# A change to a kernel

A Trainium2 kernel in Tile for eight cores. Each change is traced through the code before it is run; then its result is given, and at the end why.

## The inputs

From the reference program:

~~~python
D_MODEL = 2048
BATCH = 1
SEQ = 256
DEPTH = 4
GRID_W = 64
CTX_LEN = 256
N_MIXERS = 3
D_BRANCH = D_MODEL
NORM_EPS = 1e-6
FOURIER_GROUPS = 8
HEAD_DIM = 64
N_HEADS = D_BRANCH // HEAD_DIM
N_KV_HEADS = 4
GQA_GROUP = N_HEADS // N_KV_HEADS
WINDOW = 128
BLOCK = 128
BAND = 3 * BLOCK
ROPE_BASE = 10000.0
ATTN_SCALE = HEAD_DIM ** -0.5
NEG_INF = -1e30
ATTN_IN = (N_HEADS + 2 * N_KV_HEADS) * HEAD_DIM + D_BRANCH
CONV_WIDTH = 31
N_FOURIER_LAYERS = (DEPTH + 2) // 3
N_ATTN_LAYERS = (DEPTH + 1) // 3
N_CONV_LAYERS = DEPTH // 3
kernel_name = 'hybrid_fourier_window_conformer_dit'
_drawn_inputs = setup_float32
def setup_float32(seed: int = 0) -> dict:
    key = jax.random.key(0)
    ks = jax.random.split(key, 20)
    f32 = jnp.float32
    def nrm(k, shape, s):
        return jax.random.normal(k, shape, f32) * s
    d, e = D_MODEL, D_BRANCH
    return {
        'x': nrm(ks[0], (BATCH, SEQ, d), 1.0),
        'c': nrm(ks[1], (BATCH, d), 1.0),
        'ctx': nrm(ks[2], (BATCH, CTX_LEN, d), 1.0),
        'c_ctx': nrm(ks[3], (d,), 1.0),
        'norm_g': 1.0 + nrm(ks[4], (DEPTH, d), 0.05),
        'ada_w': nrm(ks[5], (DEPTH, d, 3 * d), 0.5 * d ** -0.5),
        'ada_b': nrm(ks[6], (DEPTH, 3 * d), 0.02),
        'four_w_in': nrm(ks[7], (N_FOURIER_LAYERS, d, 2 * e), d ** -0.5),
        'four_w_out': nrm(ks[8], (N_FOURIER_LAYERS, e, d), e ** -0.5),
        'attn_w_in': nrm(ks[9], (N_ATTN_LAYERS, d, ATTN_IN), d ** -0.5),
        'attn_sink': nrm(ks[10], (N_ATTN_LAYERS, N_HEADS), 0.5),
        'attn_w_out': nrm(ks[11], (N_ATTN_LAYERS, e, d), e ** -0.5),
        'conv_w_in': nrm(ks[12], (N_CONV_LAYERS, d, 3 * e), d ** -0.5),
        'conv_dw_w': nrm(ks[13], (N_CONV_LAYERS, CONV_WIDTH, e), CONV_WIDTH ** -0.5),
        'conv_dw_b': nrm(ks[14], (N_CONV_LAYERS, e), 0.02),
        'conv_ln_g': 1.0 + nrm(ks[15], (N_CONV_LAYERS, e), 0.05),
        'conv_ln_b': nrm(ks[16], (N_CONV_LAYERS, e), 0.02),
        'conv_w_out': nrm(ks[17], (N_CONV_LAYERS, e, d), e ** -0.5),
        'final_g': 1.0 + nrm(ks[18], (d,), 0.05),
    }
def setup_float32(seed=0):
    import zlib
    import numpy as np
    out = dict(_drawn_inputs(seed))
    spreads = {}
    factors = {'ctx': 4.026,
     'norm_g': 3.09,
     'ada_b': 2.86,
     'attn_sink': 64.0,
     'conv_dw_b': 8.0,
     'conv_ln_g': 7.604,
     'conv_ln_b': 25.312}
    for name, (base, spread) in spreads.items():
        noise = np.random.default_rng([zlib.crc32(name.encode()), seed]).standard_normal(out[name].shape)
        drawn = base * np.exp(spread * noise) if base else spread * noise
        out[name] = __import__('jax').numpy.asarray(drawn.astype(out[name].dtype))
    for name, factor in factors.items():
        out[name] = (out[name] * factor).astype(out[name].dtype)
    return out
def setup_inputs():
    return {k: jnp.asarray(v).astype(jnp.bfloat16) for k, v in setup_float32(0).items()}
~~~

## The kernel

This version passes the check below. Parts that the changes do not touch are left out, as marked.

~~~python
import numpy as np
import ml_dtypes
import concourse.bass as bass
from concourse import mybir
BF = mybir.dt.bfloat16
F32 = mybir.dt.float32
FR = mybir.dt.float32r
AF = mybir.ActivationFunctionType
ALU = mybir.AluOpType
AX = mybir.AxisListType
G = [list(range(8))]
D = 2048
T = 256
EPS = 1e-6
def input_shard_spec():
    return {}
def _consts():
    eye = np.eye(128)
# ... lines 19 to 61 left out
def kernel(tc, ins, outs):
    nc = tc.nc
    v, act, gp, pe, sp = nc.vector, nc.scalar, nc.gpsimd, nc.tensor, nc.sync
# ... lines 65 to 81 left out
    ):
        def psa(shape=(128, 512), dt=F32):
            return ppa.tile(list(shape), dt, name="psa", tag="psa")
        def psb(shape=(128, 512), dt=F32):
            return ppb.tile(list(shape), dt, name="psb", tag="psb")
        def pso(shape=(128, 512), dt=F32):
            return ppo.tile(list(shape), dt, name="pso", tag="pso")
        def gt(name, shape, dt=BF):
# ... lines 90 to 99 left out
        XG0 = [full(XGx, T), full(XGc, T)]
        XG1 = [full(XGx, 258), full(XGc, 258)]
        XG2 = XG3 = halves(XGx, 130)
        YG0 = [full(YGx, T), full(YGc, T)]
        YG1 = YG2 = YG3 = halves(YGx, 128)
        OG = [YGc[:, h * 2048 : (h + 1) * 2048].rearrange("p (r f) -> p r f", r=8) for h in range(2)]
# ... lines 106 to 110 left out
        SS0 = stat("ss0", 4)
        SS1 = [stat(f"ss1{s}", 2) for s in range(2)]
        SS2 = [stat(f"ss2{h}", 1) for h in range(2)]
        ST2 = [stat(f"st2{h}", 2) for h in range(2)]
        SS3 = [stat(f"ss3{h}", 1) for h in range(2)]
        SSF = [stat(f"ssf{h}", 1) for h in range(2)]
# ... lines 117 to 121 left out
        ):
            free_sems = list(cc.sems)
            def send(dst, src, pat):
                s = free_sems.pop(0)
                inc = cc.remote_dma_broadcast_einops(dst, src[:], remote_sem=s, repeat=pat)
                cc.wait_inc(s, inc, acquire=[dst])
            PK = "R p k f -> S p (R k) f"
            PM = "R p f -> S p R f"
            cb = per.tile([128, 384], BF, name="cb")
            cf = per.tile([128, 258], FR, name="cf")
            cst = per.tile([128, 1024], FR, name="cst")
# ... lines 133 to 139 stand in the diff
            sink_bf = per.tile([128, 4], BF, name="sink_bf")
            gb_bf = per.tile([128, T], BF, name="gb_bf")
            fg_bf = per.tile([128, T], BF, name="fg_bf")
            xtok = [per.tile([128, 2, T], BF, name="xtokx"), per.tile([128, 2, T], BF, name="xtokc")]
            def off(base=0, w=256):
                return bass.ds(pid * w + base, w)
            def cols(ap, **kw):
                return ap.rearrange("a (k c) -> a k c", c=128)
            warm = per.tile([128, 1], F32, name="warm")
            v.memset(warm[:], 0.0)
            act.activation(warm[:], warm[:], AF.Silu)
# ... lines 151 to 166 stand in the diff
                    tc.add_manual_dep(i, chain[-lag], SYNC, reason="few weight pieces in the DMA rings at a time")
                chain.append(i.name)
            def load(name, w, base, pieces=4):
                t = wp.tile([128, 16, 256], BF, name=name, tag="w")
                src = w.rearrange("(k p) c -> p k c", p=128)
                n = 16 // pieces
                for i in range(pieces):
                    paced(name, t[:, i * n : (i + 1) * n, :], src[:, i * n : (i + 1) * n, off(base)])
# ... lines 175 to 186 stand in the diff
            paced("cst", cst[:].bitcast(F32), cs_d[:, :])
            load("wo0", ins["four_w_out"][0], 0)
            load_ada(0, "gt")
            load_ada(1, "sc")
            load_ada(1, "sh")
            wkv = per.tile([128, 16, 128], BF, name="wkv")
            asrc = ins["attn_w_in"][0].rearrange("(k p) c -> p k c", p=128)
            kvo = (pid // 2) * 64
            for i in range(2):
                for j in range(2):
                    kk = slice(j * 8, j * 8 + 8)
                    paced("wkv", wkv[:, kk, i * 64 : i * 64 + 64], asrc[:, kk, bass.ds(kvo + 2048 + 256 * i, 64)])
            load("wq1", ins["attn_w_in"][0], 0)
            paced("ropet", ropet[:].bitcast(F32), rope_d[:, :])
            load("wz1", ins["attn_w_in"][0], 2560)
            sp.dma_start(out=sink_bf[:], in_=ins["attn_sink"][0][bass.ds(pid * 4, 4)].partition_broadcast(128))
# ... lines 203 to 208 stand in the diff
            load("wz2", ins["conv_w_in"][0], 2 * D)
            load_ada(2, "gt")
            load_ada(3, "sc")
            load_ada(3, "sh")
            load("wo2", ins["conv_w_out"][0], 0)
# ... lines 214 to 228 left out
            shp = per.tile([128, 16, 32], BF, name="shp")
# ... lines 230 to 232 left out
            v.memset(csil[:], 0.0)
            v.memset(shp[:], 0.0)
            v.memset(gpad[:], 0.0)
            vc = per.tile([128, 40], F32, name="vc")
            pt = psb((128, 32), BF)
# ... lines 238 to 266 stand in the diff
                for k in range(16):
                    j = k % 4
                    pe.matmul(pr[32 * j : 32 * j + 32, :], stat_cols[:, k, :], w[:, k, :], start=(k < 4), stop=(k >= 12),
                              tile_position=(0, 32 * j))
                rows = sb.tile([128, 256], FR, name="rows", bufs=4)
                if ev == "v":
                    v.tensor_copy(rows[:], pr[:])
                else:
                    act.copy(rows[:], pr[:])
                return rows
            def row_cols(rows):
                pc = psb((128, 2, 2))
                for h in range(2):
                    pe.matmul(pc[:, h, :], rows[:, h * 128 : (h + 1) * 128], SEL, start=True, stop=True)
                return pc
            def ada_rows(l, w, ev="v"):
                return row_product(csil, units[f"{w}{l}"], ev)
            def ada_fin(l, w, rows):
# ... lines 285 to 287 left out
                bias = scb1[:, l, :] if w == "sc" else AB[:, l, j, :]
                for s in range(2):
# ... lines 290 to 292 left out
                    if w == "sc":
                        v.tensor_tensor(out=t[:, s, :], in0=t[:, s, :], in1=NG[:, l, :], op=ALU.mult)
                ada[(w, l)] = t
            HALF = [slice(0, 128), slice(128, 256)]
            ALL = slice(0, T)
            def stat_cols(dst, sq, h):
# ... lines 299 to 326 stand in the diff
                p = pso((128, n * 128))
                for i, cv in enumerate(colvals):
                    v.tensor_scalar(out=dgt[:, i * 128 : (i + 1) * 128], in0=EYEF, scalar1=cv, scalar2=scale[i], op0=ALU.mult, op1=ALU.mult)
                pe.matmul(p[:], ones_r[:], dgt[:, 0 : n * 128], start=True, stop=True)
                return p
            def rstd_bc(ss, n, dst, w=None):
                w = rms_cols(ss, n) if w is None else w
                p = bcast([w[:, i : i + 1] for i in range(n)], [1.0 / 16] * n)
                act.copy(dst, p[:])
            def proj(wt, b, xg, n):
                p = psa((128, n))
                for k in range(16):
                    pe.matmul(p[:], wt[:, k, b * 128 : (b + 1) * 128], xg[:, k, 0:n], start=(k == 0), stop=(k == 15))
                return p
            def bias_of(p, col, half=False):
                bt = sb.tile([128, 1], F32, name="bt", bufs=16)
                v.reduce_sum(out=bt[:], in_=p[:, col : col + 2], axis=AX.X)
# ... lines 344 to 350 stand in the diff
                p = psa()
                for dk in range(2):
                    pe.matmul(p[:], u[:, dk, tb * 128 : (tb + 1) * 128], CS[:, dk, :], start=(dk == 0), stop=(dk == 1))
                v.tensor_copy(uc[:, tb, :], p[:, 0:256])
                act.mul(us[:, tb, :], p[:, 256:512], -1.0)
# ... lines 356 to 367 left out
            def msg(n):
                t = sb.tile([128, 2 * 258], BF, name="msg", tag="msg", bufs=6)
                return t[:, 0 : 2 * n].rearrange("p (k f) -> p k f", k=2)
# ... lines 371 to 374 left out
            def shift_cols(l, s, xm, n):
                sh = ada[("sh", l)][:, s, :]
# ... lines 377 to 386 left out
            def squares(s, tok):
                n = tok.stop - tok.start
                if n == T:
                    sq = sb.tile([128, 2, T], F32, name="sq", tag="xa")[:].bitcast(FR)
                else:
                    sq = sb.tile([128, 2, n], FR, name="sq")[:]
                act.activation(sq, xT[s][:, :, tok], AF.Square)
                return sq
            dg = per.tile([128, 31, 2, 128], BF, name="dg")
            def taps(a, b, eng):
                for i in range(a, b):
                    if eng is v:
# ... lines 399 to 424 stand in the diff
                sz0.append(act_tile(f"sz0{s}", "sz"))
                uc0.append(act_tile(f"uc0{s}", "uc"))
                us0.append(act_tile(f"us0{s}", "us"))
# ... lines 428 to 437 stand in the diff
            for s in range(2):
                sh = ada[("sh", 0)][:, s, :]
                v.tensor_copy(shm[:, :, s], sh)
                v.tensor_tensor(out=shm[:, :, 2 + s], in0=sh, in1=shm[:, :, s], op=ALU.subtract)
# ... lines 442 to 476 stand in the diff
            ada_fin(1, "sc", r1)
            pre = [pre_x(0, s) for s in range(2)]
            ada_fin(1, "sh", r2)
            xm1 = [msg(258), msg(258)]
            for s in range(2):
                shift_cols(1, s, xm1[s], T)
            def out_block(l, s, wo, yg, tok, pre, xm, b):
# ... lines 484 to 486 left out
                return lambda: (
                    v.scalar_tensor_tensor(out=xm[:, b, 0:n], in0=p[:], scalar=ga[:, b : b + 1], in1=xa[:, b, tok], op0=ALU.mult, op1=ALU.add),
                    v.scalar_tensor_tensor(out=xT[s][:, b, tok], in0=p[:], scalar=ada[("gt", l)][:, s, b : b + 1],
                                           in1=xT[s][:, b, tok], op0=ALU.mult, op1=ALU.add),
                )[0]
            wo0 = units["wo0"]
# ... lines 493 to 499 stand in the diff
            for h in range(2):
                stat_cols(ssm[:, h : h + 1], sq, h)
# ... lines 502 to 525 stand in the diff
            V = per.tile([128, 4, 64], BF, name="V")
            def qproj(b):
                p = proj(units["wq1"], b, XG1[0], 258)
                bt = bias_of(p, T)
                t = scaled(p, rs1[:, 0, :])
# ... lines 531 to 534 left out
            def qrope(b, t1):
                p = psb((128, T))
                pe.matmul(p[:], ROT, qb[:, b, :], start=True, stop=True)
                t2 = sb.tile([128, T], F32, name="t2")
                v.tensor_tensor(out=t2[:], in0=p[:], in1=SIN, op=ALU.mult)
                v.tensor_tensor(out=qr[:, b, :], in0=t1[:], in1=t2[:], op=ALU.add)
            tq0 = qproj(0)
            t1 = sb.tile([64, T], FR, name="t1k", bufs=1)
            t2 = sb.tile([64, T], FR, name="t2k", bufs=1)
            gp.tensor_tensor(out=t1[:], in0=kvb[0:64, 0:256], in1=COS[0:64], op=ALU.mult)
# ... lines 545 to 556 stand in the diff
                p = proj(units["wz1"], b, XG1[0], 258)
                bt = bias_of(p, T)
                hb = sb.tile([128, 1], F32, name="hb", bufs=4)
                v.tensor_scalar(out=hb[:], in0=bt[:], scalar1=0.5, scalar2=None, op0=ALU.mult)
                t = scaled(p, rs1[:, 0, :])
                th = sb.tile([128, T], F32, name="thz", tag="t1")
                act.activation(th[:], t[:], AF.Tanh, bias=hb[:], scale=0.5)
# ... lines 564 to 577 stand in the diff
            es = per.tile([128, 8], F32, name="es")
            den = per.tile([128, 8], F32, name="den")
            rcp = per.tile([128, 8], F32, name="rcp")
# ... lines 581 to 596 stand in the diff
                for c in range(4):
                    pe.transpose(pt[:, c, :], Ps[u][:, c * 128 : (c + 1) * 128], eye)
                PT = sb.tile([128, 4, 128], BF, name="PT", bufs=3)
                if u % 2 == 0:
                    v.tensor_copy(PT[:], pt[:])
                else:
                    act.copy(PT[:], pt[:])
                PTs[u] = PT
            def pvm(u):
                for c in range(4):
                    pe.matmul(po[:, u, :], PTs[u][:, c, :], V[:, c, :], start=(c == 0), stop=(c == 3))
# ... lines 608 to 617 left out
            def ytr(q, ob):
                pt = psb((128, 2, 128), BF)
                for blk in range(2):
                    pe.transpose(pt[:, blk, :], ob[:, 2 * blk : 2 * blk + 2, :].rearrange("p a d -> p (a d)"), eye)
# ... lines 622 to 665 stand in the diff
                for b in range(2):
                    out_block(l, 0, wo, YG[0], HALF[0], pre, xms[0], b)()
                send(XG[0], xms[0], PK)
                sqa = squares(0, HALF[0])
                out_block(l, 0, wo, YG[1], HALF[1], pre, xms[1], 0)()
                stat_send(SS[0], sqa)
# ... lines 672 to 698 stand in the diff
                        bg[b] = sb.tile([128, 1], F32, name="hb", bufs=4)
                        v.tensor_scalar(out=bg[b][:], in0=bias_of(p, 128)[:], scalar1=0.5, scalar2=None, op0=ALU.mult)
                    t = scaled(p, rs2[:, h, :])
                    th = sb.tile([128, 128], F32, name="th", bufs=4)
                    act.activation(th[:], t[:], AF.Tanh, bias=bg[b][:], scale=0.5)
# ... lines 704 to 722 left out
            def conv(h, bs=(0, 1)):
                for b in bs:
                    p = psa((128, 128))
                    for k in range(31):
                        pe.matmul(p[:], dg[:, k, b, :], gpad[:, b, k + h * 128 : k + h * 128 + 128], start=(k == 0), stop=(k == 30))
                    act.activation(yb[:, b, HALF[h]], p[:], AF.Identity, bias=DWB[:, b : b + 1])
                    act.activation(ysq[:, b, HALF[h]], p[:], AF.Square, bias=DWB[:, b : b + 1])
# ... lines 730 to 734 left out
            def ln_cols(h):
                tot = sb.tile([128, 2], F32, name="lt")
                nmean = sb.tile([128, 1], F32, name="nmean")
                e1 = sb.tile([128, 1], F32, name="e1")
                ve = sb.tile([128, 1], F32, name="lve")
# ... lines 740 to 755 stand in the diff
                    sl = sb.tile([128, 128], F32, name="lns")
                    v.tensor_tensor(out=e[:], in0=yb[:, b, HALF[h]].bitcast(F32), in1=p[:, 0:128], op=ALU.mult)
                    v.tensor_tensor(out=f[:], in0=e[:], in1=p[:, 128:256], op=ALU.add)
# ... lines 759 to 773 stand in the diff
            rg = ada_rows(2, "gt", "a")
            r1 = ada_rows(3, "sc", "a")
            r2 = ada_rows(3, "sh", "a")
            cv = ln_cols(1)
            ln_apply(1, cv)
# ... lines 779 to 785 stand in the diff
            uc3 = act_tile("uc3", "uc")
            us3 = act_tile("us3", "us")
            b3 = {}
            def ev3(p, nm, fn, dst, h, b):
                if h == 0:
# ... lines 791 to 806 stand in the diff
            rows = ada_rows(3, "gt")
            xp = psb((128, 2, T))
            for h in range(2):
                for k in range(2):
                    pe.transpose(xp[:, h, k * 128 : (k + 1) * 128], xT[0][:, k, HALF[h]], EYEF)
# ... lines 812 to 817 left out
            four_y(uc3, us3, sz3, HALF[1], ymF[1])
            send(YG3[1], ymF[1], PK)
            pg = psb((128, T))
            pe.matmul(pg[:], SELB, rows[:], start=True, stop=True)
# ... lines 822 to 847 stand in the diff
~~~

## The check

Each version is built for the chip and then run in the instruction-level simulator with its race detector on. The run must end, and the outputs must be finite and agree with the reference within bounds. A version can fail by a data race, a semaphore race, a deadlock, NaN or inf, wrong values, a read of memory that it has not written, or a refusal by the build. The simulator fills memory that was never written with NaN and refuses most reads of bytes that still belong to an earlier tile. Tile gives a tile its slot at its first write; tiles of one tag take their slots in the order in which the code first writes them, while other ready work may be reordered; a deadlock over slots is found when the kernel is built.

## Change 1, to the kernel above

~~~diff
--- before.py
+++ after.py
@@ -133,7 +133,8 @@
             ropet = per.tile([128, 896], FR, name="ropet")
             eye = cb[:, 0:128]
             vec = per.tile([32, 128], BF, name="vec")
-            vecb = per.tile([38, 128], BF, name="vecb")
+            veca = per.tile([32, 128], BF, name="veca")
+            vecb = per.tile([6, 128], BF, name="vecb")
             vec2 = per.tile([62, 128], BF, name="vec2")
             sinkb = per.tile([128, 4], F32, name="sinkb")
             nsink = per.tile([128, 4], F32, name="nsink")
@@ -151,16 +152,18 @@
             sp.dma_start(out=vec[0:16, :], in_=ins["c"][0].rearrange("(k c) -> k c", c=128))
             sp.dma_start(out=cb[:], in_=bf_d[:, :])
             sp.dma_start(out=vec[16:32, :], in_=ins["c_ctx"].rearrange("(k c) -> k c", c=128))
-            sp.dma_start(out=xtok[0][:], in_=ins["x"][0].rearrange("(b p) f -> p b f", p=128)[:, :, off()])
-            act.dma_start(out=xtok[1][:], in_=ins["ctx"][0].rearrange("(b p) f -> p b f", p=128)[:, :, off()])
+            gp.dma_start(out=veca[0:8, :], in_=cols(ins["norm_g"][:, off()]))
+            gp.dma_start(out=veca[8:32, :], in_=cols(ins["ada_b"].rearrange("l (j f) -> (l j) f", j=3)[:, off()]))
             gp.dma_start(out=vec2[:], in_=ins["conv_dw_w"][0][:, off()].rearrange("t (k c) -> t k c", c=128))
             units = {}
             chain = []
             SYNC = mybir.DependencyInfo(mybir.DependencyClass.Sync, mybir.DependencyReason.DATA)
             pieces_of = {}
+            lags = [4]
             def hold(unit, piece, inst):
                 tc.add_manual_dep(pieces_of[unit][piece], inst.ins.name, SYNC, reason="the exchange goes ahead of this weight piece")
-            def paced(unit, dst, src, lag=4):
+            def paced(unit, dst, src):
+                lag = lags[0]
                 i = sp.dma_start(out=dst, in_=src).ins
                 pieces_of.setdefault(unit, []).append(i)
                 if len(chain) >= lag:
@@ -175,12 +178,12 @@
                 units[name] = t
             def load_ada(l, w):
                 load(f"{w}{l}", ins["ada_w"][l], {"sh": 0, "sc": 1, "gt": 2}[w] * D)
-            gp.dma_start(out=vecb[0:8, :], in_=cols(ins["norm_g"][:, off()]))
-            gp.dma_start(out=vecb[8:32, :], in_=cols(ins["ada_b"].rearrange("l (j f) -> (l j) f", j=3)[:, off()]))
             load_ada(0, "sc")
+            sp.dma_start(out=xtok[0][:], in_=ins["x"][0].rearrange("(b p) f -> p b f", p=128)[:, :, off()])
             act.dma_start(out=cf[:].bitcast(F32), in_=f_d[:, :])
+            sp.dma_start(out=xtok[1][:], in_=ins["ctx"][0].rearrange("(b p) f -> p b f", p=128)[:, :, off()])
             for i, nm in enumerate(["conv_dw_b", "conv_ln_g", "conv_ln_b"]):
-                gp.dma_start(out=vecb[32 + 2 * i : 34 + 2 * i, :], in_=ins[nm][0][off()].rearrange("(k c) -> k c", c=128))
+                gp.dma_start(out=vecb[2 * i : 2 * i + 2, :], in_=ins[nm][0][off()].rearrange("(k c) -> k c", c=128))
             load("wu0", ins["four_w_in"][0], 0)
             load_ada(0, "sh")
             load("wz0", ins["four_w_in"][0], D)
@@ -203,6 +206,7 @@
             load_ada(1, "gt")
             load_ada(2, "sc")
             load_ada(2, "sh")
+            lags[0] = 3
             load("wo1", ins["attn_w_out"][0], 0)
             load("wg2", ins["conv_w_in"][0], D)
             load("wa2", ins["conv_w_in"][0], 0)
@@ -238,29 +242,29 @@
             pe.transpose(pt[:], vec[:], eye[0:32, 0:32])
             cs32 = per.tile([128, 32], F32, name="cs32")
             act.activation(cs32[:], pt[:], AF.Silu)
-            dwc = per.tile([128, 62], F32, name="dwc")
-            pt2 = psb((128, 62), BF)
-            pe.transpose(pt2[:], vec2[:], eye[0:62, 0:62])
             for i in range(2):
                 hi, src = csil[:, :, i], cs32[:, 16 * i : 16 * i + 16]
                 v.tensor_copy(hi, src)
                 v.tensor_tensor(out=csil[:, :, 2 + i], in0=src, in1=hi, op=ALU.subtract)
-            xT = [per.tile([128, 2, T], F32, name="xTx"), per.tile([128, 2, T], F32, name="xTc")]
-            for s in range(2):
-                pt = psa((128, 2, T), BF)
-                for k in range(2):
-                    for b in range(2):
-                        pe.transpose(pt[:, k, b * 128 : (b + 1) * 128], xtok[s][:, b, k * 128 : (k + 1) * 128], eye)
-                v.tensor_copy(xT[s][:], pt[:])
-            v.tensor_scalar(out=dwc[:], in0=pt2[:], scalar1=0.5, scalar2=None, op0=ALU.mult)
-            pt = psb((128, 38), BF)
-            pe.transpose(pt[:], vecb[:], eye[0:38, 0:38])
-            v.tensor_copy(vc[:, 0:38], pt[:])
+            pt = psb((128, 32), BF)
+            pe.transpose(pt[:], veca[:], eye[0:32, 0:32])
+            v.tensor_copy(vc[:, 0:32], pt[:])
             NG = vc[:, 0:8].rearrange("p (l k) -> p l k", l=4)
             AB = vc[:, 8:32].rearrange("p (l j k) -> p l j k", l=4, j=3)
             DWB, LNG, LNB = vc[:, 32:34], vc[:, 34:36], vc[:, 36:38]
             scb1 = per.tile([128, 4, 2], F32, name="scb1")
             v.tensor_scalar(out=scb1[:], in0=AB[:, :, 1, :], scalar1=1.0, scalar2=None, op0=ALU.add)
+            dwc = per.tile([128, 62], F32, name="dwc")
+            pt = psb((128, 62), BF)
+            pe.transpose(pt[:], vec2[:], eye[0:62, 0:62])
+            v.tensor_scalar(out=dwc[:], in0=pt[:], scalar1=0.5, scalar2=None, op0=ALU.mult)
+            xT = [per.tile([128, 2, T], F32, name="xTx"), per.tile([128, 2, T], F32, name="xTc")]
+            def stream_in(s):
+                pt = psa((128, 2, T), BF)
+                for k in range(2):
+                    for b in range(2):
+                        pe.transpose(pt[:, k, b * 128 : (b + 1) * 128], xtok[s][:, b, k * 128 : (k + 1) * 128], eye)
+                return lambda: v.tensor_copy(xT[s][:], pt[:])
             ada = {}
             def row_product(stat_cols, w, ev):
                 pr = psb((128, 256))
@@ -299,28 +303,44 @@
                 p = psb((128, 2))
                 for k in range(2):
                     pe.matmul(p[:], sq[:, k, h * 128 : (h + 1) * 128], ones_r[:, 0:2], start=(k == 0), stop=(k == 1))
-                v.tensor_copy(dst, p[:, 0:1])
-            def rsqrt(ve, n):
+                return v.tensor_copy(dst, p[:, 0:1])
+            def run(steps):
+                try:
+                    while True:
+                        next(steps)
+                except StopIteration as e:
+                    return e.value
+            def rsqrt_steps(ve, n):
                 y = sb.tile([128, n], F32, name="nw_y", bufs=4)
                 a = sb.tile([128, n], F32, name="nw_a", bufs=4)
                 b = sb.tile([128, n], F32, name="nw_b", bufs=4)
                 v.tensor_scalar(out=y[:].bitcast(I32), in0=ve.bitcast(I32), scalar1=-0.5, scalar2=1597463007.0, op0=ALU.mult, op1=ALU.add)
+                yield
                 for c in (3.0, 12.0):
                     if n == 1:
                         v.scalar_tensor_tensor(out=a[:], in0=y[:], scalar=ve, in1=y[:], op0=ALU.mult, op1=ALU.mult)
                     else:
                         v.tensor_tensor(out=b[:], in0=y[:], in1=ve, op=ALU.mult)
+                        yield
                         v.tensor_tensor(out=a[:], in0=b[:], in1=y[:], op=ALU.mult)
+                    yield
                     y2 = sb.tile([128, n], F32, name="nw_y", bufs=4)
                     v.scalar_tensor_tensor(out=y2[:], in0=a[:], scalar=c, in1=y[:], op0=ALU.subtract, op1=ALU.mult)
                     y = y2
+                    yield
                 return y
-            def rms_cols(ss, n):
+            def rsqrt(ve, n):
+                return run(rsqrt_steps(ve, n))
+            def rms_steps(ss, n):
                 tot = sb.tile([128, n], F32, name="tot", bufs=4)
                 ve = sb.tile([128, n], F32, name="ve", bufs=4)
                 v.tensor_reduce(out=tot[:], in_=ss.rearrange("p r h -> p h r"), axis=AX.X, op=ALU.add)
+                yield
                 v.tensor_scalar(out=ve[:], in0=tot[:], scalar1=1.0 / D, scalar2=EPS, op0=ALU.mult, op1=ALU.add)
-                return rsqrt(ve[:], n)
+                yield
+                return (yield from rsqrt_steps(ve[:], n))
+            def rms_cols(ss, n):
+                return run(rms_steps(ss, n))
             def bcast(colvals, scale):
                 n = len(colvals)
                 dgt = sb.tile([128, 512], FR, name="dgt", bufs=2)
@@ -344,7 +364,7 @@
                 return bt
             def scaled(p, rstd):
                 n = rstd.shape[-1]
-                t = sb.tile([128, n], F32, name="scl", tag=f"scl{n}", bufs=6 if n == 256 else 4)
+                t = sb.tile([128, n], F32, name="scl", tag=f"scl{n}", bufs=7 if n == 256 else 4)
                 v.tensor_tensor(out=t[:], in0=p[:, 0:n], in1=rstd, op=ALU.mult)
                 return t
             def dft1(u, tb, uc, us):
@@ -399,26 +419,39 @@
                         v.tensor_scalar(out=dg[:, i // 2, i % 2, :], in0=eye, scalar1=dwc[:, i : i + 1], scalar2=None, op0=ALU.mult)
                     else:
                         act.mul(dg[:, i // 2, i % 2, :], eye, dwc[:, i : i + 1])
+            taps(0, 5, v)
+            rows = ada_rows(0, "sc")
+            ins_ = [stream_in(s) for s in range(2)]
+            ins_[0]()
+            ada_fin(0, "sc", rows)
+            sqs = []
+            for s in range(2):
+                xm = msg(T)
+                if s == 1:
+                    ins_[1]()
+                for k in range(2):
+                    i = v.tensor_scalar(out=xm[:, k, :], in0=xT[s][:, k, :], scalar1=ada[("sc", 0)][:, s, k : k + 1], scalar2=None, op0=ALU.mult)
+                send(XG0[s], xm, PK)
+                sqs.append(squares(s, ALL))
+            hold("sh0", 0, i)
             ssm = smsg(4)
-            sqs = [squares(s, ALL) for s in range(2)]
             for s in range(2):
                 for h in range(2):
                     stat_cols(ssm[:, 2 * s + h : 2 * s + h + 1], sqs[s], h)
             send(SS0, ssm, PM)
-            taps(0, 8, v)
-            taps(8, 24, act)
-            rows = ada_rows(0, "sc")
-            ada_fin(0, "sc", rows)
-            for s in range(2):
-                xm = msg(T)
-                for k in range(2):
-                    i = v.tensor_scalar(out=xm[:, k, :], in0=xT[s][:, k, :], scalar1=ada[("sc", 0)][:, s, k : k + 1], scalar2=None, op0=ALU.mult)
-                send(XG0[s], xm, PK)
-            hold("sh0", 0, i)
+            pt = psb((128, 6), BF)
+            pe.transpose(pt[:], vecb[:], eye[0:6, 0:6])
+            v.tensor_copy(vc[:, 32:38], pt[:])
+            taps(5, 20, v)
+            taps(20, 40, act)
             rs0 = sb.tile([128, 2, T], F32, name="rs0", tag="rs", bufs=1)
-            rstd_bc(SS0, 4, rs0[:].rearrange("p s f -> p (s f)"))
-            taps(24, 38, v)
-            taps(38, 62, act)
+            rs0f = rs0[:].rearrange("p s f -> p (s f)")
+            w0 = rms_cols(SS0, 4)
+            def heat(n):
+                p = psa()
+                for _ in range(n):
+                    pe.matmul(p[:, 0:384], eye, cb[:], start=True, stop=True)
+            heat(9)
             u0, sz0, uc0, us0 = [], [], [], []
             for s in range(2):
                 u0.append(act_tile(f"u0{s}", "u"))
@@ -428,10 +461,13 @@
             uv = {}
             def p0(s, b):
                 uv[s, b] = scaled(proj(units["wu0"], b, XG0[s], T), rs0[:, s, :])
-            p0(0, 0)
-            p0(0, 1)
+            pr = [proj(units["wu0"], b, XG0[0], T) for b in range(2)]
+            rstd_bc(None, 4, rs0f, w0)
+            taps(40, 62, act)
+            for b in range(2):
+                uv[0, b] = scaled(pr[b], rs0[:, 0, :])
             p0(1, 0)
-            rows = ada_rows(0, "sh", "a")
+            rows = ada_rows(0, "sh")
             p0(1, 1)
             ada_fin(0, "sh", rows)
             shm = sb.tile([128, 2, 4], BF, name="shm")
@@ -442,35 +478,34 @@
             send(SHG[:], shm, PK)
             def z0(s, b):
                 return scaled(proj(units["wz0"], b, XG0[s], T), rs0[:, s, :])
-            zt = [z0(0, 0)]
+            zt = [z0(0, 0), z0(0, 1)]
             v.tensor_copy(shp[:, :, 0:4], SHG[:])
             b0 = per.tile([128, 2, 2, 2], F32, name="b0")
-            rows = row_product(shp, units["wu0"], "a")
-            zt.append(z0(0, 1))
+            rows = row_product(shp, units["wu0"], "v")
+            rz = row_product(shp, units["wz0"], "a")
+            zc = [z0(1, 0)]
             v.tensor_copy(b0[:, 0, :, :], row_cols(rows)[:])
             for s in range(2):
                 for b in range(2):
                     act.activation(u0[s][:, b, :], uv[s, b][:], AF.Identity, bias=b0[:, 0, b, s : s + 1])
-            rows = row_product(shp, units["wz0"], "v")
-            dft1(u0[0], 0, uc0[0], us0[0])
-            v.tensor_copy(b0[:, 1, :, :], row_cols(rows)[:])
-            dft1(u0[0], 1, uc0[0], us0[0])
-            zc = [z0(1, 0)]
+            v.tensor_copy(b0[:, 1, :, :], row_cols(rz)[:])
             for b in range(2):
                 act.activation(sz0[0][:, b, :], zt[b][:], AF.Silu, bias=b0[:, 1, b, 0:1])
+            dft1(u0[0], 0, uc0[0], us0[0])
+            dft1(u0[0], 1, uc0[0], us0[0])
+            zc.append(z0(1, 1))
             ym = [msg(T), msg(T)]
             i = four_y(uc0[0], us0[0], sz0[0], ALL, ym[0])
             send(YG0[0], ym[0], PK)
-            hold("sc1", 0, i)
+            hold("wkv", 0, i)
             dft1(u0[1], 0, uc0[1], us0[1])
             dft1(u0[1], 1, uc0[1], us0[1])
-            zc.append(z0(1, 1))
             for b in range(2):
                 act.activation(sz0[1][:, b, :], zc[b][:], AF.Silu, bias=b0[:, 1, b, 1:2])
             rg = ada_rows(0, "gt")
             i = four_y(uc0[1], us0[1], sz0[1], ALL, ym[1])
             send(YG0[1], ym[1], PK)
-            hold("sh1", 0, i)
+            hold("wq1", 0, i)
             ada_fin(0, "gt", rg)
             r1 = ada_rows(1, "sc")
             r2 = ada_rows(1, "sh", "a")
@@ -493,7 +528,6 @@
             for b in range(2):
                 i = out_block(0, 0, wo0, YG0[0], ALL, pre[0], xm1[0], b)()
             send(XG1[0], xm1[0], PK)
-            hold("wkv", 0, i)
             sq = squares(0, ALL)
             ssm = smsg(2)
             ev = out_block(0, 1, wo0, YG0[1], ALL, pre[1], xm1[1], 0)
@@ -502,24 +536,24 @@
             send(SS1[0], ssm, PM)
             ev()
             ev = out_block(0, 1, wo0, YG0[1], ALL, pre[1], xm1[1], 1)
+            ev()
+            send(XG1[1], xm1[1], PK)
+            sqc = squares(1, ALL)
             w1x = rms_cols(SS1[0], 2)
-            i = ev()
-            send(XG1[1], xm1[1], PK)
-            hold("wq1", 0, i)
-            sqc = squares(1, ALL)
             rs1 = sb.tile([128, 2, T], F32, name="rs1", tag="rs", bufs=1)
             kvb = act_tile("kvb", "u")[:].rearrange("p a b -> p (a b)")
-            def kv(s):
-                p = proj(wkv, 0, XG1[s], 258)
+            def kv(s, p):
                 bt = bias_of(p, T)
                 t = scaled(p, rs1[:, s, :])
                 act.activation(kvb[:, s * 256 : (s + 1) * 256], t[:], AF.Identity, bias=bt[:])
-            rstd_bc(None, 2, rs1[:, 0, :], w1x)
-            kv(0)
+            p = proj(wkv, 0, XG1[0], 258)
             ssm = smsg(2)
             for h in range(2):
-                stat_cols(ssm[:, h : h + 1], sqc, h)
+                i = stat_cols(ssm[:, h : h + 1], sqc, h)
             send(SS1[1], ssm, PM)
+            hold("sc2", 0, i)
+            rstd_bc(None, 2, rs1[:, 0, :], w1x)
+            kv(0, p)
             qb = act_tile("qb", "uc")
             qr = act_tile("qr", "us")
             K = act_tile("K", "u")[:].rearrange("p a b -> p (a b)")
@@ -545,12 +579,15 @@
             v.tensor_tensor(out=t2[:], in0=kvb[0:64, 0:256], in1=SIN[0:64], op=ALU.mult)
             tq1 = qproj(1)
             qrope(0, tq0)
-            rstd_bc(SS1[1], 2, rs1[:, 1, :])
-            kv(1)
-            qrope(1, tq1)
             pk = psa()
             pe.matmul(pk[:, 0:256], IDUP[0:64], t1[:], start=True, stop=False)
             pe.matmul(pk[:, 0:256], RDUP[0:64], t2[:], start=False, stop=True)
+            w1c = rms_cols(SS1[1], 2)
+            p = proj(wkv, 0, XG1[1], 258)
+            qrope(1, tq1)
+            rstd_bc(None, 2, rs1[:, 1, :], w1c)
+            kv(1, p)
+            act.copy(K[:, 0:256], pk[:, 0:256])
             pv = psb((128, 4, 64))
             sz1 = act_tile("sz1", "sz")
             def zproj(b):
@@ -564,14 +601,18 @@
                 zb = sb.tile([128, T], F32, name="zb", tag="t2")
                 act.activation(zb[:], t[:], AF.Identity, bias=bt[:])
                 v.scalar_tensor_tensor(out=sz1[:, b, :], in0=th[:], scalar=1.0, in1=zb[:], op0=ALU.add, op1=ALU.mult)
+            v.tensor_copy(sinkb[:], sink_bf[:])
+            v.tensor_scalar(out=nsink[:], in0=sink_bf[:], scalar1=-1.0, scalar2=None, op0=ALU.mult)
             zproj(0)
             pe.matmul(pk[:, 256:512], IDUP[0:64], kvb[0:64, 256:512], start=True, stop=True)
             for c in range(4):
                 pe.matmul(pv[:, c, :], kvb[64:128, c * 128 : (c + 1) * 128], IDUP[64:128, 64:128], start=True, stop=True)
-            act.copy(K, pk[:])
+            act.copy(K[:, 256:512], pk[:, 256:512])
             v.tensor_scalar(out=V[:], in0=pv[:], scalar1=0.5, scalar2=None, op0=ALU.mult)
-            v.tensor_copy(sinkb[:], sink_bf[:])
-            v.tensor_scalar(out=nsink[:], in0=sink_bf[:], scalar1=-1.0, scalar2=None, op0=ALU.mult)
+            rg = ada_rows(1, "gt")
+            zproj(1)
+            r1 = ada_rows(2, "sc", "a")
+            r2 = ada_rows(2, "sh", "a")
             mx = per.tile([128, 8], F32, name="mx")
             nm = per.tile([128, 8], F32, name="nm")
             rsum = per.tile([128, 8], F32, name="rsum")
@@ -581,16 +622,21 @@
             po = pso((128, 8, 64))
             Ps, PTs = {}, {}
             ymA = [msg(128), msg(128)]
+            qps = {}
             def qk(u):
                 q, h = u // 4, u % 4
                 blk, hf = h // 2, (h % 2) * 64
                 p = psa()
                 pe.matmul(p[:], qr[hf : hf + 64, blk, HALF[q]], K[hf : hf + 64, :], start=True, stop=False)
                 pe.matmul(p[:, (1 - q) * 128 : (2 - q) * 128], eye, MASK[q], start=False, stop=True)
-                v.reduce_max(out=mx[:, u : u + 1], in_=p[:], axis=AX.X)
+                qps[u] = p
+            def mxm(u):
+                h = u % 4
+                v.reduce_max(out=mx[:, u : u + 1], in_=qps[u][:], axis=AX.X)
                 v.scalar_tensor_tensor(out=nm[:, u : u + 1], in0=mx[:, u : u + 1], scalar=-0.125, in1=nsink[:, h : h + 1], op0=ALU.mult, op1=ALU.min)
+            def ex(u):
                 P = sb.tile([128, 512], BF, name="P", bufs=4)
-                act.activation(P[:], p[:], AF.Exp, bias=nm[:, u : u + 1], scale=0.125, accum_out=rsum[:, u : u + 1])
+                act.activation(P[:], qps[u][:], AF.Exp, bias=nm[:, u : u + 1], scale=0.125, accum_out=rsum[:, u : u + 1])
                 Ps[u] = P
             def tr(u):
                 pt = psb((128, 4, 128), BF)
@@ -622,44 +668,43 @@
                 i = v.tensor_tensor(out=ymA[q][:], in0=pt[:], in1=sz1[:, :, HALF[q]], op=ALU.mult)
                 send(YG1[q], ymA[q], PK)
                 return i
-            qk(0)
-            qk(1)
-            qk(2)
-            zproj(1)
+            qk(0), mxm(0), ex(0)
+            qk(1), mxm(1), ex(1)
+            qk(2), mxm(2), ex(2)
+            qk(3)
             tr(0)
-            qk(3)
             tr(1)
+            mxm(3), ex(3)
+            qk(4), mxm(4), ex(4)
             pvm(0)
-            qk(4)
             tr(2)
+            qk(5), mxm(5)
             pvm(1)
-            qk(5)
             tr(3)
+            ex(5)
+            qk(6), mxm(6), ex(6)
+            pvm(2)
+            tr(4)
             norm(0)
-            pvm(2)
             pvm(3)
             ob0 = oscale(0)
-            qk(6)
-            tr(4)
-            ytr(0, ob0)
-            qk(7)
+            qk(7), mxm(7)
             tr(5)
+            ex(7)
+            hold("wz2", 0, ytr(0, ob0))
             pvm(4)
             tr(6)
             pvm(5)
             tr(7)
             norm(1)
+            ada_fin(1, "gt", rg)
             pvm(6)
-            rg = ada_rows(1, "gt")
+            ada_fin(2, "sc", r1)
             pvm(7)
             ob1 = oscale(1)
-            r1 = ada_rows(2, "sc", "a")
+            ada_fin(2, "sh", r2)
             ytr(1, ob1)
-            r2 = ada_rows(2, "sh", "a")
-            ada_fin(1, "gt", rg)
-            ada_fin(2, "sc", r1)
-            ada_fin(2, "sh", r2)
-            def advance(l, wo, YG, XG, SS, first):
+            def advance(l, wo, YG, XG, SS):
                 xms = [msg(130), msg(128)]
                 pre = pre_x(l, 0)
                 shift_cols(l + 1, 0, xms[0], 128)
@@ -672,27 +717,25 @@
                 out_block(l, 0, wo, YG[1], HALF[1], pre, xms[1], 1)()
                 send(XG[1], xms[1], PK)
                 sqb = squares(0, HALF[1])
-                return sqb
+                return stat_send(SS[1], sqb)
             def stat_send(dst, sq):
                 m = smsg(1)
-                stat_cols(m[:, 0:1], sq, 0)
+                i = stat_cols(m[:, 0:1], sq, 0)
                 send(dst, m, PM)
-            def first_blocks(w, XG, SS, h, rs, sqb):
-                ps = []
-                for b in range(2):
-                    ps.append(proj(w, b, XG[h], 130 if h == 0 else 128))
-                if sqb is not None:
-                    stat_send(SS[1], sqb)
-                rstd_bc(SS[h], 1, rs[:, h, :])
+                return i
+            def first_blocks(w, XG, SS, h, rs):
+                cw = rms_cols(SS[h], 1)
+                ps = [proj(w, b, XG[h], 130 if h == 0 else 128) for b in range(2)]
+                rstd_bc(None, 1, rs[:, h, :], cw)
                 return ps
-            sqb = advance(1, units["wo1"], YG1, XG2, SS2, None)
+            hold("gt2", 0, advance(1, units["wo1"], YG1, XG2, SS2))
             sz2 = act_tile("sz2", "sz")
             rs2 = per.tile([128, 2, 128], F32, name="rs2")
             ba, bg, bz = {}, {}, {}
-            def gproj(h, sqb):
+            def gproj(h):
                 n = 130 if h == 0 else 128
                 ths = []
-                ps = first_blocks(units["wg2"], XG2, SS2, h, rs2, sqb)
+                ps = first_blocks(units["wg2"], XG2, SS2, h, rs2)
                 for b in range(2):
                     p = ps[b]
                     if h == 0:
@@ -740,16 +783,14 @@
                 mw = sb.tile([128, 1], F32, name="mw")
                 v.tensor_reduce(out=tot[:], in_=ST2[h].rearrange("p r h -> p h r"), axis=AX.X, op=ALU.add)
                 v.tensor_scalar(out=nmean[:], in0=tot[:, 0:1], scalar1=-1.0 / D, scalar2=None, op0=ALU.mult)
-                v.tensor_scalar(out=e1[:], in0=tot[:, 1:2], scalar1=1.0 / D, scalar2=EPS, op0=ALU.mult, op1=ALU.add)
-                sm = sb.tile([128, 1], F32, name="sm")
-                v.tensor_scalar(out=sm[:], in0=nmean[:], scalar1=-1.0, scalar2=None, op0=ALU.mult)
-                v.scalar_tensor_tensor(out=ve[:], in0=sm[:], scalar=nmean[:], in1=e1[:], op0=ALU.mult, op1=ALU.add)
+                v.tensor_scalar(out=e1[:], in0=tot[:, 1:2], scalar1=D * EPS, scalar2=None, op0=ALU.add)
+                v.scalar_tensor_tensor(out=ve[:], in0=nmean[:], scalar=tot[:, 0:1], in1=e1[:], op0=ALU.mult, op1=ALU.add)
                 w = rsqrt(ve[:], 1)
                 v.tensor_tensor(out=mw[:], in0=w[:], in1=nmean[:], op=ALU.mult)
                 return [w[:], mw[:]]
             ymC = [msg(128), msg(128)]
             def ln_apply(h, cv):
-                p = bcast(cv, [1.0 / 16, 1.0 / 16])
+                p = bcast(cv, [D ** 0.5 / 16, D ** 0.5 / 16])
                 for b in range(2):
                     e = sb.tile([128, 128], F32, name="lne")
                     f = sb.tile([128, 128], F32, name="lnf")
@@ -759,15 +800,16 @@
                     act.activation(sl[:], f[:], AF.Silu, scale=LNG[:, b : b + 1], bias=LNB[:, b : b + 1])
                     v.tensor_tensor(out=ymC[h][:, b, :], in0=sl[:], in1=sz2[:, b, HALF[h]], op=ALU.mult)
                 send(YG2[h], ymC[h], PK)
-            gproj(0, sqb)
-            gproj(1, None)
+            gproj(0)
+            gproj(1)
             conv(0)
             zproj2(0, 0)
             ln_send(0)
             zproj2(0, 1)
-            conv(1)
             cv = ln_cols(0)
+            conv(1, (0,))
             ln_apply(0, cv)
+            conv(1, (1,))
             zproj2(1, 0)
             ln_send(1)
             zproj2(1, 1)
@@ -779,7 +821,7 @@
             ada_fin(2, "gt", rg)
             ada_fin(3, "sc", r1)
             ada_fin(3, "sh", r2)
-            sqb = advance(2, units["wo2"], YG2, XG3, SS3, None)
+            hold("gt3", 0, advance(2, units["wo2"], YG2, XG3, SS3))
             rs3 = per.tile([128, 2, 128], F32, name="rs3")
             u3 = act_tile("u3", "u")
             sz3 = act_tile("sz3", "sz")
@@ -791,16 +833,16 @@
                     b3[nm, b] = bias_of(p, 128)
                 t = scaled(p, rs3[:, h, :])
                 act.activation(dst[:, b, HALF[h]], t[:], fn, bias=b3[nm, b][:])
-            def u_in(h, sqb):
-                ps = first_blocks(units["wu3"], XG3, SS3, h, rs3, sqb)
+            def u_in(h):
+                ps = first_blocks(units["wu3"], XG3, SS3, h, rs3)
                 for b in range(2):
                     ev3(ps[b], "u", AF.Identity, u3, h, b)
             def z_in(h, b):
                 ev3(proj(units["wz3"], b, XG3[h], 130 if h == 0 else 128), "z", AF.Silu, sz3, h, b)
-            u_in(0, sqb)
+            u_in(0)
             z_in(0, 0)
             z_in(0, 1)
-            u_in(1, None)
+            u_in(1)
             dft1(u3, 0, uc3, us3)
             z_in(1, 0)
             dft1(u3, 1, uc3, us3)
@@ -822,26 +864,39 @@
             gbc = per.tile([128, T], F32, name="gbc")
             v.tensor_tensor(out=gbc[:], in0=pg[:], in1=gb_bf[:], op=ALU.add)
             x4 = act_tile("x4", "sz")
-            raws = []
-            for h in range(2):
+            got = {}
+            def final_steps(h):
+                w = yield from rms_steps(SSF[h], 1)
+                rst = sb.tile([128, 1], F32, name="rst")
+                v.tensor_scalar(out=rst[:], in0=w[:], scalar1=1.0 / 16, scalar2=None, op0=ALU.mult)
+                yield
+                v.tensor_scalar(out=OG[h][:, 0:6, :], in0=OG[h][:, 0:6, :], scalar1=rst[:], scalar2=None, op0=ALU.mult)
+                act.mul(OG[h][:, 6:8, :], OG[h][:, 6:8, :], rst[:])
+                sp.dma_start(out=out[0, h * 128 : (h + 1) * 128, :].rearrange("t (r f) -> t r f", r=8), in_=OG[h])
+                yield
+            def last_steps(h):
                 p = psa((128, T))
                 for k in range(16):
                     pe.matmul(p[:], YG3[h][:, k, :], units["wo3"][:, k, :], start=(k == 0), stop=(k == 15))
                 t = sb.tile([128, T], F32, name="fo")
                 v.tensor_tensor(out=t[:], in0=p[:], in1=gbc[:], op=ALU.mult)
+                yield
                 v.tensor_tensor(out=x4[:, h, :], in0=t[:], in1=xres[:, h, :], op=ALU.add)
                 sq = sb.tile([128, T], BF, name="fsq")
                 m = smsg(1)
                 act.activation(sq[:], x4[:, h, :], AF.Square, accum_out=m[:])
                 send(SSF[h], m, PM)
+                yield
                 raw = sb.tile([128, T], BF, name="raw")
                 v.tensor_tensor(out=raw[:], in0=x4[:, h, :], in1=fg_bf[:], op=ALU.mult)
                 send(OG[h], raw, PM)
-            for h in range(2):
-                w = rms_cols(SSF[h], 1)
-                om = OG[h]
-                rst = sb.tile([128, 1], F32, name="rst")
-                v.tensor_scalar(out=rst[:], in0=w[:], scalar1=1.0 / 16, scalar2=None, op0=ALU.mult)
-                v.tensor_scalar(out=om[:, 0:5, :], in0=OG[h][:, 0:5, :], scalar1=rst[:], scalar2=None, op0=ALU.mult)
-                act.mul(om[:, 5:8, :], OG[h][:, 5:8, :], rst[:])
-                sp.dma_start(out=out[0, h * 128 : (h + 1) * 128, :].rearrange("t (r f) -> t r f", r=8), in_=om)
+                yield
+            run(last_steps(0))
+            a, b = last_steps(1), final_steps(0)
+            next(a)
+            next(b), next(b)
+            next(a)
+            next(b), next(b)
+            next(a)
+            run(b)
+            run(final_steps(1))
~~~

### Trace

1. The hunks in order.
 - vecb[38] becomes veca[32] plus vecb[6].
 - The veca and xtok loads move. `paced` takes its lag from `lags` (4, then 3 from wo1).
 - The 32-row transpose fills vc 0:32, and `stream_in` is split into transpose and copy.
 - `stat_cols` returns its copy. `rsqrt` and `rms` become generators.
 - Tag scl256 goes from 6 to 7 slots.
 - The layer 0 start is reordered, `heat` is added, and the taps are split anew.
 - Shift products are reordered. Holds move to wkv, wq1, sc2, wz2, gt2 and gt3.
 - Layer 1 issues the kv projections before the rstd broadcast, K is copied in halves, and `qk` splits into qk/mxm/ex.
 - `advance` now sends SS[1] itself.
 - The layer norm statistics are scaled by D.
 - The final phase is interleaved through generators.

2. Vectors. norm_g fills veca rows 0:8 and ada_b fills 8:32, so all 32 rows exist before `pe.transpose(pt[:], veca[:], eye[0:32, 0:32])`. The three conv vectors fill vecb rows 0:2, 2:4 and 4:6. The later transpose has 6 bf16 columns, an even count. The Trainium skill's PSUM page says a 2-byte transpose writes pairs, so an odd count would zero a neighbour; 6 and 62 are even. NG, AB and scb1 use only columns 0:32. DWB, LNG and LNB are first used in conv, after `v.tensor_copy(vc[:, 32:38], pt[:])`. No byte is read unwritten.

3. Taps. Ranges 0–5, 5–20, 20–40 and 40–62 cover all 62 entries of dg, each once. dwc is written before `taps(0, 5, v)`.

4. Generators. `rms_steps` returns through `yield from` the tile that `rsqrt_steps` returns, and `run` passes on `e.value`. For n=1 the yields are reduce, ve, seed, a, y2, a, y2. Each call makes three nw_y tiles with four slots, and w0, w1x and w1c are each consumed by a broadcast before the next call. Slots suffice.

5. Layer 0 start. Does anything read xT before its copy? `ins_[0]()` precedes s=0's message and `ins_[1]()` precedes s=1's. Both psa tiles are live only until those copies, and the row products use psb. `squares` takes two xa slots, as many as the old list held at once. The last `tensor_scalar` gates sh0. It needs sc0, xtok, vec, cb, cf, veca and, through DVE order, vec2; vec, cb, sc0 and both xtok loads are issued on sp ahead of sh0, and the others ride act and gp. That hold has no cycle.

6. `heat(9)`: operands eye [128,128] and cb [128,384] bf16, output 384 fp32 columns = 1536 bytes, inside one bank. Nothing reads it, so the tile is released after the ninth matmul, and every matmul has start=True. Then `pr` takes two psa tiles; their readers need w0 and the pso broadcast, neither of which needs another psa slot. gproj already held two psa tiles together. No slot cycle.

7. scl256. Live tiles in order are uv(0,0), uv(0,1), uv(1,0), uv(1,1), zt0, zt1, zc0: seven. The eighth, z0(1,1), is written after the u0 activations, which free four and depend only on b0 from `rows`. Seven slots match exactly; with six, zc0 would be written before any release in the code. Growth is 1 KiB for this tag plus roughly 256 bytes for veca; the total cannot be formed from the printed lines.

8. Shared buffers. XG1 overlays XG0. Can a remote core overwrite XGx early? XG1[0] leaves only after YG0[0] from all cores has arrived. Each YG0[0] needs sz0[0] and u0[0], so both wz0 and both wu0 projections of stream x are finished. Stream c closes through YG0[1] the same way. XG2 overlays XG1[0]: ymA[0] reads `sz1[:, :, HALF[q]]`, hence both zprojs, plus Q and K. XG3[0] follows YG2[0], which needs sz2 half 0 in both blocks, and zproj2(0,1) is still before `ln_apply(0, cv)`. The data dependences keep each overlay safe.

9. Holds. A piece waits for a named instruction; a cycle needs that instruction to depend on this piece or a later one.
 - wkv waits for four_y(x): wu0, sh0, wz0, cst, all earlier.
 - wq1 waits for four_y(c): likewise, plus gt0 through PE order, also earlier.
 - sc2 waits for the ctx stat copy: wo0, gt0, sc1, sh1, plus wkv through PE order, all earlier.
 - wz2 waits for ytr(0): wq1, ropet, wz1 and, through PE order, gt1, sc2, sh2; these precede wz2.
 - gt2 waits for advance(1): wo1, gt1, sc2, sh2, earlier.
 - gt3 waits for advance(2): wo2, gt2, sc3, sh3, which stand before the left-out load lines.

 `stat_send` and `ytr` return the instruction. Lag 3 only tightens the chain.

10. Layer 1. DVE runs `w1x` before the SS1[1] stat copies. w1x needs SS1[0], which every core sends earlier, so cores do not wait on each other. Does the second pk group disturb the first? `act.copy(K[:, 0:256], ...)` reads a finished group, and the later start=True clears bits, not data, as the skill's PSUM page states. Tile orders the same-bank accesses. K's two halves are both written before qk(0). sinkb and nsink are written before zproj(0). rows has four slots; rg, r1 and r2 hold three.

11. Attention. P has 4 slots: after ex(4) units 2, 3 and 4 are live; tr(2) and tr(3) precede ex(5), leaving 4 and 5. PT has 3: after tr(4), units 2 has been consumed and 3, 4 remain; after tr(7), 6 and 7. Each ex(u) precedes tr(u), each tr(u) precedes pvm(u), and oscale(0) follows pvm(3). norm's body is left out; rsum for units 0–3 exists by norm(0) and for 4–7 by norm(1). In code order at most one score tile is live: each is read by its mxm and ex before the next qk.

12. Layer norm. nmean = −S/D, e1 = Q + D·EPS, ve = −S²/D + Q + D·EPS = D(var+EPS). The two unhalved Newton steps give factors −2 and then −8, together 16, so w = 16/√(D(var+EPS)). `D ** 0.5 / 16` restores rstd, and mw carries the same factor. The value is unchanged.

13. First blocks and final phase. SS[1] is sent once, from `advance`; the send count is unchanged. `last_steps(0)` runs out, issuing SSF[0] and OG[0], before final_steps(0) begins. Three next(a) calls reach the last yield, after `send(OG[h], raw, PM)`, so OG[1] is sent before `run(final_steps(1))`. Slices 0:6 and 6:8 cover all eight ranks, and the output DMA follows both by dependency. `got` is unused.

14. No fault is found. The riskiest access is the seventh live scl256 tile, closed by `bufs=7`, with the moved holds next, closed by load order. The unseen SBUF total and pool depths leave some doubt. The forecast is a pass.

Verdict before the run: it passes the check (chance of passing: 84 in 100).

### Result

The version passed the check.

## Why change 1 passed

A near version deadlocked:

~~~text
concourse.bass_interp.DeadlockException: Deadlock detected!
Tile scl_722 (needed by I-723, InstTensorTensor from kernel.py::368) is waiting for a slot of tag 'scl256' of pool 'sb' (bufs=6); all of that tag's slots are held by scl_553, scl_555, scl_574, scl_612, scl_644, scl_663.
If the tiles on a line above must be live at the same time, raise bufs= for their tag or give some of them another tag.
Core 0, ins I-215, InstDMACopy from kernel.py::167 deadlocked waiting for instruction I-780, InstTensorTensor from kernel.py::386 to complete in instruction I-215
[cut]
~~~

From that version to this one:

~~~diff
--- before.py
+++ after.py
@@ -365,5 +365,5 @@
             def scaled(p, rstd):
                 n = rstd.shape[-1]
-                t = sb.tile([128, n], F32, name="scl", tag=f"scl{n}", bufs=6 if n == 256 else 4)
+                t = sb.tile([128, n], F32, name="scl", tag=f"scl{n}", bufs=7 if n == 256 else 4)
                 v.tensor_tensor(out=t[:], in0=p[:, 0:n], in1=rstd, op=ALU.mult)
                 return t
~~~

The place most easily broken is the scl256 tag in layer 0. Every `scaled` call with 256 columns takes one slot of it. The change moves `z0(1, 0)` ahead of the `u0` activations; `z0(0, 1)` already stood ahead of them. In code order, seven tiles are then written before any of them has a printed reader: four in `uv`, two in `zt`, and `zc = [z0(1, 0)]`. The first readers are the activations into `u0[s]`, which need `b0`. That comes from `v.tensor_copy(b0[:, 0, :, :], row_cols(rows)[:])`, written after the seventh tile.

`bufs=7 if n == 256` gives exactly that many slots. The eighth tile, `zc.append(z0(1, 1))`, stands after the activations that free four.

The near version differs only in `bufs=6`. Its message shows scl_722 waiting for a slot while six tiles hold all of them, so the shortage comes from the message. By count, scl_722 is likely `z0(1, 0)` and the six are likely the `uv` and `zt` tiles. The DMA I-215 waiting for I-780 is likely a consequence through a hold; the rest of the message is cut.

The deciding rule, from the check's description, is that tiles of one tag are first written in code order, each taking its slot then; and here `tc.manual_schedule` makes each engine issue in the order written, so on DVE the copy into `b0` cannot pass a seventh tile that waits for a slot.

On a chip. No chip run of this version is shown, and a pass in the simulator leaves that open.

The trace in hindsight. The forecast was right. Step 7 decided it: it counted seven live tiles and said six would leave the seventh written before any release, which the near version's message bears out.

One phrase there is false: the `u0` activations "depend only on b0 from `rows`". Each also reads its `uv[s, b]` tile, which needs `rs0`; both are written earlier, so the conclusion stands.

Step 9's remark on gt3 leaned on left-out load lines, step 11's on norm's unseen body, and step 7 left the SBUF total unformed. The pass settles these doubts for the build and simulator: the space fits, and the moved holds make no cycle.

To carry over. When a reordering moves producers of one tag ahead of the first reader that frees a slot, count in code order the tiles written before that reader and compare the count with `bufs`.
